# A change to a kernel

A Trainium2 kernel in raw Bass. Each change is traced through the code before it is run; then its result is given, and at the end why.

## The inputs

From the reference program:

~~~python
D_MODEL = 1024
BATCH = 1
SEQ = 512
DEPTH = 1
GRID_W = 64
CTX_LEN = 256
N_MIXERS = 4
EPS = 1e-6
N_MOD = 6
FNET_GROUPS = 4
FNET_GROUP_DIM = D_MODEL // FNET_GROUPS
NA_HEADS = 16
NA_HEAD_DIM = D_MODEL // NA_HEADS
NA_WIN_ROWS = 8
NA_WIN_COLS = 16
SG_CHUNK = 128
SG_GROUPS = 4
SG_DIM = D_MODEL
SG_GROUP_DIM = SG_DIM // SG_GROUPS
ATT_HEADS = 16
ATT_KV_HEADS = 4
ATT_GROUP = ATT_HEADS // ATT_KV_HEADS
ATT_HEAD_DIM = D_MODEL // ATT_HEADS
ATT_Q_BLOCK = 128
ROPE_THETA = 10000.0
FFN_DIM = 2816
FFN_CONV = 3
MIX_WIDTH = D_MODEL
RWKV_WIDTH = MIX_WIDTH // 2
POOL_WIDTH = MIX_WIDTH - RWKV_WIDTH
HEAD_SIZE = 64
N_HEADS = RWKV_WIDTH // HEAD_SIZE
D_DECAY_LORA = max(32, int(round(1.8 * RWKV_WIDTH ** 0.5 / 32)) * 32)
D_AAA_LORA = max(32, int(round(1.8 * RWKV_WIDTH ** 0.5 / 32)) * 32)
D_GATE_LORA = max(32, int(round(0.6 * RWKV_WIDTH ** 0.8 / 32)) * 32)
POOL_WINDOWS = (2, 4, 8, 16)
N_POOL_GROUPS = len(POOL_WINDOWS)
RWKV_COLS = sum(SPLIT_SIZES[:6])
def setup_inputs(seed=0):
    out = dict(first_inputs(seed))
    for name, value in second_inputs(seed + 1).items():
        if name != "x":
            out[name + "_2"] = value
    return out
def setup_inputs(seed=0):
    import zlib
    import numpy as np
    out = dict(_drawn_inputs(seed))
    spreads = {}
    factors = {'b_mod': 4.217,
     'g_norm_mix': 8.0,
     'g_norm_ffn': 7.515,
     'b_ffn_conv': 38.191,
     'w_lora_up_2': 7.835,
     'a0_2': 4.908,
     'ln_b_2': 8.0,
     'k_k_2': 3.08}
    for name, (base, spread) in spreads.items():
        noise = np.random.default_rng([zlib.crc32(name.encode()), seed]).standard_normal(out[name].shape)
        drawn = base * np.exp(spread * noise) if base else spread * noise
        out[name] = jnp.asarray(drawn.astype(out[name].dtype))
    for name, factor in factors.items():
        out[name] = (out[name] * factor).astype(out[name].dtype)
    return out
~~~

## The kernel

This version passes the check below. Parts that the changes do not touch are left out, as marked.

~~~python
from contextlib import ExitStack
import numpy as np
import concourse.bass as bass
from concourse import mybir
P = 128
T = 512
D = 1024
KT = D // P
F = 2816
FT = F // P
TT_ = T // P
FG = 256
NCOS = T // 2 + 2
NSIN = T // 2
NF = NCOS + NSIN
RW = 512
HS = 64
PAIRS = RW // P
CH = 64
NCH = T // CH
NCP = NCH // 2
EPS = 1e-6
GN_EPS = 64e-5
L2_EPS = 1e-12
KAPPA = float(np.exp(-0.5))
WINDOWS = (2, 4, 8, 16)
PADW = 16
LEVELS = (1, 2, 4, 8, 16, 32)
IN_STARTS_RW = [1536, 1600] + [s + P * p for p in range(PAIRS) for s in (512, 0, 1024)]
IN_STARTS = IN_STARTS_RW + [1696 + P * g for g in range(len(WINDOWS))]
U_DFT = 0
U_FNET = 1
# ... lines 33 to 36 left out
U_IN = U_DN1 + FT
U_OUT = U_IN + len(IN_STARTS)
U_UP2 = U_OUT + KT
U_DN2 = U_UP2 + 2 * FT
NU = U_DN2 + FT
RING = 4
AHEAD = 3
VEC = {}
NVEC = 0
# ... lines 46 to 51 left out
NCONST = 3 * P + len(WINDOWS) * PADW
NMASK = 4 * P + len(LEVELS) * P + P
INVERT = range(2, len(LEVELS) + 1)
LAST = len(LEVELS)
def fnet_bank(m):
    return 6 if m == 0 else (m - 1) % 4
class Buffers:
    def __init__(self, bank, MB, MK, planes, TT, T, U, X, AA, BT, KT, VT, MT, GH, S, RP, y, ysq, OV, sd):
        self.bank, self.MB, self.MK, self.planes, self.TT, self.T = bank, MB, MK, planes, TT, T
        self.U, self.X, self.AA, self.BT, self.KT, self.VT = U, X, AA, BT, KT, VT
        self.MT, self.GH, self.S, self.RP, self.y, self.ysq, self.OV, self.sd = MT, GH, S, RP, y, ysq, OV, sd
def _per_level(inner, outer):
    return [x.format(n=n) for n in INVERT for x in inner + (outer if n < LAST else [])]
PE_STEPS = (["tA", "tB", "tK", "tV"] + [f"L{i}" for i in range(NCP)] + [f"K{i}" for i in range(NCP)] + ["t1a", "t1b"]
# ... lines 66 to 68 left out
VE_STEPS = (["tB"] + [f"L{i}" for i in range(NCP)] + [f"K{i}" for i in range(NCP)] + ["D1a", "D1b", "t1b"]
            + _per_level(["D{n}a", "D{n}b"], ["t{n}b"])
            + ["GHb", "RP", "MTa", "MTb", "Na", "Nb"] + [f"S{c}" for c in range(1, NCH - 1)]
            + ["Y", "yc", "yn", "out"])
AC_STEPS = (["planes", "tA", "tK", "tV", "t1a"] + _per_level(["U{n}a", "U{n}b"], ["t{n}a"])
            + ["AV", "GHa", "OV", "sq", "sd", "affine"])
PO_STEPS = ["zero"] + [f"X{n}" for n in INVERT]
def at(steps, pair, name):
    return pair // 2 * len(steps) + steps.index(name) + 1
LAG = 14
def in_turns(pair_program, closing):
    def lane(q):
        for p in range(q, PAIRS, 2):
            yield from pair_program(p)
    even, odd, after_even = lane(0), lane(1), closing()
    for _ in range(LAG):
        next(even)
    for _ in even:
        next(odd)
    for _ in odd:
        next(after_even, None)
    for _ in after_even:
        pass
def build(nc, a_vec, a_const, a_mask, a_x, a_xt, a_cs, a_wmod, a_w, a_lora, a_pool, out):
    f32, f32r = mybir.dt.float32, mybir.dt.float32r
    ACT = mybir.ActivationFunctionType
    ALU = mybir.AluOpType
    MUL, ADD, SUB, MAX = ALU.mult, ALU.add, ALU.subtract, ALU.max
    with ExitStack() as ctx:
        lo_edge = (nc.sbuf_base + 63) // 64 * 64
        place = [lo_edge]
        def reserve(n_floats):
            o = place[0]
            place[0] += (4 * n_floats + 31) // 32 * 32
            return o
        def view(name, shape, offset, dt=f32):
            return nc.alloc_sbuf_tensor_at(name, shape, dt, offset=offset)
        def fresh(name, shape, dt=f32):
            return view(name, shape, reserve(int(np.prod(shape[1:]))), dt)
        raw = fresh("raw", [P, RING, D])
        o_whi, o_wlo = reserve(RING * D), reserve(RING * D)
# ... lines 110 to 112 left out
        o_act = reserve(2 * KT * T)
        act_hi = view("act_hi", [P, KT, T], o_act, f32r)
        act_lo = view("act_lo", [P, KT, T], o_act + 4 * KT * T, f32r)
        o_hid = reserve(2 * FT * T)
        hid_hi = view("hid_hi", [P, FT * T], o_hid, f32r)
        hid_lo = view("hid_lo", [P, FT * T], o_hid + 4 * FT * T, f32r)
        o_misc = reserve(3 * D)
        o_acc = reserve(D)
        sumsq = fresh("sumsq", [P, T])
        o_rstd = reserve(T)
        rstd = view("rstd", [P, T], o_rstd)
# ... lines 124 to 128 left out
        ident, ones, bones = const[:, 0:P], const[:, P:2 * P], const[:, 2 * P:3 * P]
        inv_count = const[:, 3 * P:]
# ... lines 131 to 133 left out
        def v(name, i=0, n=1):
            return vec[:, VEC[name] + i:VEC[name] + i + n]
        def mod(which, m):
            return mods[:, which * KT + m:which * KT + m + 1]
# ... lines 138 to 155 left out
        o_tb = o_misc + 4 * 4 * T
        def tiles(name, first, n=1):
            return view(name, [P, n, T], o_hid + 4 * T * first)
        rA, rR, rB, rK = (tiles(n, 4 * i, 4) for i, n in enumerate(("rA", "rR", "rB", "rK")))
        rV, rBonus, rG = tiles("rV", 16, 4), tiles("rBonus", 20, 4), tiles("rG", 24, 4)
        pooled = tiles("pooled", 28, 4)
        pk, sg, ag, cs, iv, nr, sq = (tiles(n, 32 + i) for i, n in enumerate(("pk", "sg", "ag", "cs", "iv", "nr", "sqk")))
        wa, gx, scan_mask = tiles("wa", 39), tiles("gx", 40), tiles("scan_mask", 41)
        pads = view("pads", [P, 2, T + 4], o_misc + 4 * T)
        diff = view("diff", [P, T], o_misc)
        lora = view("lora", [P, 2, RW], o_acc)
        g_lora = view("g_lora", [P, RW], o_tb)
        w_pool = view("w_pool", [P, len(WINDOWS), P], o_tb + 4 * T)
        pool_a = view("pool_a", [P, PADW + T], o_misc)
        pool_b = view("pool_b", [P, PADW + T], o_hid + 4 * T * 42)
        pool_c = view("pool_c", [P, PADW + T], o_hid + 4 * T * 32)
        pchunk = fresh("pchunk", [P, PAIRS, NCH])
        assert place[0] <= nc.sbuf_usable_end, (place[0], nc.sbuf_usable_end)
        act_out = view("act_out", [P, KT, T], o_act)
        def half_set(n, **places):
            def w(name, shape):
                return view(f"{name}{n}", shape, places[name])
            return Buffers(
                MB=w("MB", [P, NCP, 4, P]), MK=w("MK", [P, NCP, 4, P]), planes=w("planes", [P, NCP, 4, P]), TT=w("TT", [P, NCP, 2, P]),
                T=w("T", [P, NCP, 2, P]), U=w("U", [P, NCP, 2, P]), X=w("X", [P, NCP, 2, P]), AA=w("AA", [P, NCP, 2, P]),
                BT=w("BT", [P, T]), KT=w("KT", [P, T]), VT=w("VT", [P, T]),
                MT=view(f"MT{n}", [P, NCH, P], places["planes"]), GH=view(f"GH{n}", [P, 2, 2 * NCP, HS], places["planes"] + 8 * T),
                S=view(f"S{n}", [P, NCH, P], places["U"]), RP=view(f"RP{n}", [P, T], places["X"]),
                y=view(f"y{n}", [P, T], places["T"]), ysq=view(f"ysq{n}", [P, T], places["T"] + 4 * T),
                OV=view(f"OV{n}", [P, T], places["AA"]), sd=view(f"sd{n}", [P, T], places["AA"] + 4 * T), bank=4 * n)
        t4 = 4 * T
        sets = [half_set(0, MB=o_act, MK=o_act + 4 * t4, planes=o_act + 8 * t4, TT=o_hid + 32 * t4, T=o_hid + 34 * t4, U=o_hid + 36 * t4,
                         X=o_hid + 38 * t4, AA=o_hid + 40 * t4, BT=o_act + 12 * t4, KT=o_act + 13 * t4, VT=o_act + 14 * t4),
                half_set(1, MB=o_whi, MK=o_whi + 4 * t4, planes=o_wlo, TT=o_wlo + 6 * t4, T=o_wlo + 4 * t4, U=o_hid + 42 * t4,
                         X=o_misc, AA=o_misc + 2 * t4, BT=o_misc + 4 * t4, KT=o_act + 15 * t4, VT=o_rstd)]
        mask4 = sumsq
        mask_lv = view("mask_lv", [P, len(LEVELS) + 1, P], o_acc)
        mask_bd = mask_lv[:, len(LEVELS), :]
        ps = ctx.enter_context(nc.psum_tensor("ps", [P, 8, T], f32))
        sems = {}
        def sem(name):
            if name not in sems:
                sems[name] = ctx.enter_context(nc.semaphore(name))
            return sems[name]
# ... lines 200 to 205 left out
        tensor_step, vector_step, scalar_step, pool_step = ([sem(f"{e}_step{i}") for i in range(2)] for e in ("tensor", "vector", "scalar", "pool"))
        v_chain, a_chain = sem("v_chain"), sem("a_chain")
        block = ctx.enter_context(nc.Block())
        def step_waits(eng, p):
            def on(sems_, steps):
                return lambda name: eng.wait_ge(sems_[p % 2], at(steps, p, name))
            return on(tensor_step, PE_STEPS), on(vector_step, VE_STEPS), on(scalar_step, AC_STEPS), on(pool_step, PO_STEPS)
        def ffn_sems(s):
            return {n: sem(f"f{s}_{n}") for n in ("gate_read", "act_in", "silu", "val_read", "hid", "hid_hi", "hid_lo", "c1", "c2",
                                                  "down_tile", "x_new", "nx_hi", "nx_sq", "nx_lo", "nx_sum", "stat", "sd", "rstd")}
        @block.sync
        def _(sp):
            sp.dma_start(vec[:, :], a_vec).then_inc(sem("loaded_vec"), 16)
            for t in range(TT_):
                sp.dma_start(x_tok[:, t, :], a_x[t * P:(t + 1) * P, :]).then_inc(sem(f"loaded_x{t}"), 16)
            sp.dma_start(cs_raw[:, :, :], a_cs).then_inc(sem("loaded_cs"), 16)
            sp.dma_start(const[:, :], a_const).then_inc(sem("loaded_const"), 16)
            def load_unit(u, slot, turn):
                sp.dma_start(raw[:, slot, :], a_w[u]).then_inc(raw_full[slot], 16)
            def load_wm(i):
                if i >= 3:
                    sp.wait_ge(sem("wm_used"), i - 2)
                sp.dma_start(wm_ring[:, i % 3, :], a_wmod[i]).then_inc(wm_full[i % 3], 16)
            u = 0
            for i in range(6 * KT):
                load_wm(i)
                if i == 3:
                    sp.dma_start(xT[:, :, :], a_xt).then_inc(sem("loaded_xt"), 16)
                if i in (10, 16, 17, 18) or (i > 19 and i % 3 == 0):
                    if u >= RING:
                        sp.wait_ge(lo_done, u - RING + 1)
                    load_unit(u, u % RING, 0)
                    u += 1
            def load_through(first, last):
                n = first
                while n % RING and n < last:
                    sp.wait_ge(lo_done, n - RING + 1)
                    load_unit(n, n % RING, 0)
                    n += 1
                turns = (last - n) // RING
                if turns > 1:
                    with sp.Fori(0, turns) as i:
                        for j in range(RING):
                            sp.wait_ge(lo_done, i * RING + (n + j - RING + 1))
                            sp.dma_start(raw[:, j, :], a_w[bass.ds(i * RING + (n + j), 1)].rearrange("a p n -> p (a n)")).then_inc(raw_full[j], 16)
                    n += turns * RING
                while n < last:
                    sp.wait_ge(lo_done, n - RING + 1)
                    load_unit(n, n % RING, 0)
                    n += 1
            load_through(u, U_UP0 + 8)
            sp.wait_ge(sem("mod_mm"), 6)
            sp.dma_start(lora[:, :, :], a_lora[:, 0:2, :]).then_inc(sem("loaded_lora"), 16)
            sp.dma_start(g_lora[:, :], a_lora[:, 2, :]).then_inc(sem("loaded_lora"), 16)
            sp.dma_start(w_pool[:, :, :], a_pool).then_inc(sem("loaded_lora"), 16)
            load_through(U_UP0 + 8, U_OUT + 2)
            sp.wait_ge(sem("za_read"), PAIRS)
            sp.wait_ge(sem("in_read"), len(IN_STARTS))
            sp.dma_start(mask4[:, :], a_mask[:, 0:4 * P]).then_inc(sem("loaded_masks"), 16)
            sp.dma_start(mask_lv[:, :, :], a_mask[:, 4 * P:].rearrange("p (l t) -> p l t", t=P)).then_inc(sem("loaded_masks"), 16)
            load_through(U_OUT + 2, NU)
            for m in range(KT):
                sp.wait_ge(sem("y_out"), m + 1)
                sp.dma_start(out[m * P:(m + 1) * P, :], act_out[:, m, :]).then_inc(sem("stored"), 16)
            sp.wait_ge(sem("stored"), 16 * KT)
        @block.gpsimd
        def _(pool):
            def low(u, slot):
                pool.wait_ge(hi_done, u + 1)
                nc.gpsimd.tensor_tensor(w_lo[:, slot, :], raw[:, slot, :], w_hi[:, slot, :].bitcast(f32), SUB).then_inc(lo_done, 1)
            def low_through(first, last):
                assert first % RING == 0
                with pool.Fori(0, (last - first) // RING) as i:
                    for j in range(RING):
                        low(i * RING + (first + j), j)
                for u in range(first + (last - first) // RING * RING, last):
                    low(u, u % RING)
            low_through(0, U_OUT)
            u_next = U_OUT
            n_step = [0, 0]
            def pair(p):
                pe_did, ve_did, ac_did, _ = step_waits(pool, p)
                b = sets[p % 2]
                def did(name, ins):
                    n_step[p % 2] += 1
                    assert at(PO_STEPS, p, name) == n_step[p % 2]
                    ins.then_inc(pool_step[p % 2], 1)
                if p >= 2:
                    pool.wait_ge(vector_step[p % 2], at(VE_STEPS, p - 2, "out"))
                else:
                    pool.wait_ge(sem("in_done"), 1)
                if n_step[1 - p % 2]:
                    pool.wait_ge(pool_step[1 - p % 2], n_step[1 - p % 2])
                for h in range(2):
                    other = slice((1 - h) * HS, (2 - h) * HS)
                    for k in (0, 2):
                        ins = nc.gpsimd.memset(b.planes[other, :, k + h, :], 0.0)
                        if (h, k) != (1, 2):
                            n_chain[0] += 1
                            ins.then_inc(sem("pool_chain"), 1)
                            pool.wait_ge(sem("pool_chain"), n_chain[0])
                did("zero", ins)
                yield
                yield
                def joining(n):
                    if n == 2:
                        ve_did(f"L{NCP - 1}")
                    else:
                        pe_did(f"U{n - 1}b")
                    for c in range(NCP):
                        ins = nc.gpsimd.tensor_tensor(b.X[:, c, :, :], b.MB[:, c, 0:2, :], mask_lv[:, n - 1:n, :].to_broadcast([P, 2, P]), MUL)
                        if c < NCP - 1:
                            n_chain[0] += 1
                            ins.then_inc(sem("pool_chain"), 1)
                    did(f"X{n}", ins)
                joining(INVERT[0])
                yield
                for n in INVERT:
                    yield
                    if n < LAST:
                        joining(n + 1)
                        yield
                    yield
                for _ in range(4 + NCH + 4):
                    yield
            def closing():
                nonlocal u_next
                for waits in ((tensor_step, PE_STEPS, "GHb"), (tensor_step, PE_STEPS, f"S{NCH - 2}"), (tensor_step, PE_STEPS, f"S{NCH - 2}"), (vector_step, VE_STEPS, "out")):
                    steps, names, name = waits
                    yield
                    pool.wait_ge(steps[1], at(names, PAIRS - 1, name))
                    low(u_next, u_next % RING)
                    u_next += 1
            n_chain = [0]
            pool.wait_ge(sem("loaded_masks"), 32)
            in_turns(pair, closing)
            while u_next % RING:
# ... lines 343 to 346 left out
        def _(act):
            def after(s, n):
                act.wait_ge(s, n)
            def high(u, slot, turn, first=False):
                act.wait_ge(raw_full[slot], 16 * (turn + 1))
                if not first:
                    act.wait_ge(unit_used, u - RING + 1)
                nc.scalar.activation(w_hi[:, slot, :], raw[:, slot, :], ACT.Copy).then_inc(hi_done, 1)
            def high_n(u):
                if u < NU:
                    high(u, u % RING, u // RING, u < RING)
            n_chain = [0]
            def chain(ins):
                n_chain[0] += 1
                ins.then_inc(a_chain, 1)
                act.wait_ge(a_chain, n_chain[0])
            after(sem("loaded_vec"), 16)
            nc.scalar.activation(c_silu, v("c", 0, KT), ACT.Silu).then_inc(sem("c_silu"), 1)
# ... lines 365 to 368 left out
            after(sem("loaded_cs"), 16)
            nc.scalar.activation(cs_hi, cs_raw[:, :, :].rearrange("p a b -> p (a b)"), ACT.Copy).then_inc(sem("cs_hi"), 1)
            after(sem("x_rstd"), 1)
            for t in range(TT_):
                nc.scalar.activation(xn_hi[:, t * D:(t + 1) * D], x_tok[:, t, :], ACT.Copy, scale=x_ss[:, t:t + 1]).then_inc(sem("xn_hi"), 1)
            after(sem("cs_lo"), 1)
            for m in range(KT):
                b = 2 * (m % 3)
                after(sem("seq_mm"), m + 1)
                nc.scalar.activation(y_raw[:, m, 0:NCOS], ps[:, b, 0:NCOS], ACT.Copy).then_inc(sem("y_raw"), 1)
                nc.scalar.activation(y_raw[:, m, NCOS:NF], ps[:, b + 1, 0:NSIN], ACT.Copy).then_inc(sem("y_raw"), 1)
            for u in range(AHEAD):
# ... lines 381 to 391 left out
            def squares(s_new, s_sq, m, dst, ready=None):
                after(s_new, m + 1)
                if ready is not None:
                    after(*ready)
                nc.scalar.activation(dst, xT[:, m, :], ACT.Square).then_inc(s_sq, 1)
# ... lines 397 to 399 left out
            def root(s_stat, s_sd):
                after(s_stat, 1)
                nc.scalar.activation(rstd[:, :], ps[:, 6, :], ACT.Sqrt, bias=v("eps"), scale=1.0 / D).then_inc(s_sd, 1)
# ... lines 403 to 432 left out
            def b_conv(j):
                return vec[:, bass.ds(VEC["b_conv"] + j, 1)]
            def tap(k, j):
                return vec[:, bass.ds(VEC["conv"] + k * FT + j, 1)]
            def next_input(s, m, g):
                after(s["x_new"], m + 1)
                nc.scalar.activation(act_hi[:, m, :], xT[:, m, :], ACT.Copy, scale=v(g, m)).then_inc(s["nx_hi"], 1)
                nc.scalar.activation(sumsq[:, :] if m == 0 else sq_buf[:, m, :], xT[:, m, :], ACT.Square).then_inc(s["nx_sq"], 1)
# ... lines 441 to 458 left out
            for i in range(len(IN_STARTS)):
# ... lines 460 to 462 left out
                    after(sem("in_read"), 1)
                    nc.scalar.activation(wa[0:32, 0, :], wa[0:32, 0, :], ACT.Tanh).then_inc(sem("wa_ready"), 1)
                if i == 1:
                    after(sem("in_read"), 2)
                    nc.scalar.activation(gx[:, 0, :], gx[:, 0, :], ACT.Sigmoid).then_inc(sem("g_in"), 1)
                if 2 <= i < 2 + 3 * PAIRS and (i - 2) % 3 == 2:
# ... lines 469 to 474 left out
                    after(sem("in_read"), 3 + 3 * p)
# ... lines 476 to 482 left out
                    after(sem("g_mm"), p + 1)
                    nc.scalar.activation(rG[:, p, :], ps[:, 7, :], ACT.Copy).then_inc(sem("g_read"), 1)
            n_step = [0, 0]
            def pair(p):
                pe_did, ve_did, ac_did, po_did = step_waits(act, p)
                b = sets[p % 2]
                def did(name, ins):
                    n_step[p % 2] += 1
                    assert at(AC_STEPS, p, name) == n_step[p % 2], name
                    ins.then_inc(scalar_step[p % 2], 1)
                def copy(name, dst, bank, *pattern, **sizes):
                    pe_did(name)
                    src = ps[:, b.bank + bank, :]
                    did(name, nc.scalar.activation(dst, src.rearrange(*pattern, **sizes) if pattern else src, ACT.Copy))
                def squares_out(name, dst, half, bank):
                    copy(name, dst[:, slice(0, 2) if half == "a" else slice(2, 4), :, :], bank, "q (c h t) -> q c h t", c=2, h=2)
                po_did("zero")
                for k, src in ((0, rA), (2, rR)):
                    for h in range(2):
                        r = slice(h * HS, (h + 1) * HS)
                        ins = nc.scalar.activation(b.planes[r, :, k + h, :], src[r, p, :].rearrange("q (c t) -> q c t", t=P), ACT.Copy)
                        if (k, h) != (2, 1):
                            chain(ins)
                did("planes", ins)
                copy("tA", b.AA[:, :, :, 0:HS], 0, "q (c h k) -> q c h k", c=NCP, h=2)
                copy("tK", b.KT[:, :], 2)
                copy("tV", b.VT[:, :], 3)
                yield
                yield
                squares_out("t1a", b.T, "a", 0)
                yield
                for n in INVERT:
                    squares_out(f"U{n}a", b.U, "a", 2)
                    squares_out(f"U{n}b", b.U, "b", 3)
                    yield
                    yield
                    if n < LAST:
                        squares_out(f"t{n}a", b.T, "a", 2)
                        yield
                copy("AV", b.AA[:, :, :, HS:P], 2, "q (c h k) -> q c h k", c=NCP, h=2)
                yield
                copy("GHa", b.GH[:, :, 0:4, :], 0, "q (s g k) -> q g s k", s=4, g=2)
                yield
                copy("OV", b.OV[:, :], 2)
                yield
                yield
                for _ in range(1, NCH - 1):
                    yield
                yield
                ve_did("yc")
                did("sq", nc.scalar.activation(b.ysq[:, :], b.y[:, :], ACT.Square))
                yield
                pe_did("var")
                did("sd", nc.scalar.activation(b.sd[:, :], ps[:, b.bank + 1, :], ACT.Sqrt, bias=v("gn_eps"), scale=1.0 / HS))
                yield
                ve_did("yn")
                did("affine", nc.scalar.activation(b.y[:, :], b.y[:, :], ACT.Identity, bias=v("ln_b", p), scale=v("ln_w", p)))
                yield
            def mix_hi(p):
                nc.scalar.activation(act_hi[:, p, :], rG[:, p, :], ACT.Copy).then_inc(sem("mix_hi"), 1)
            def closing():
                act.wait_ge(vector_step[0], at(VE_STEPS, PAIRS - 2, "out"))
                mix_hi(0)
                yield
                act.wait_ge(vector_step[1], at(VE_STEPS, PAIRS - 3, "out"))
                mix_hi(1)
                yield
                mix_hi(2)
                yield
                for g in range(len(WINDOWS)):
                    after(sem("pool_mm"), g + 1)
                    nc.scalar.activation(act_hi[:, PAIRS + g, :], ps[:, g, :], ACT.Copy, scale=v("pool_scale", g)).then_inc(sem("pool_hi"), 1)
                    yield
                act.wait_ge(tensor_step[1], at(PE_STEPS, PAIRS - 1, "OV"))
                for u in range(U_OUT, U_OUT + AHEAD):
                    high_n(u)
                    yield
# ... lines 560 to 574 left out
        def _(ve):
            after = ve.wait_ge
            count = {}
            def chain(ins, name=None):
                s = v_chain if name is None else sem(name)
                count[name] = count.get(name, 0) + 1
                ins.then_inc(s, 1)
                ve.wait_ge(s, count[name])
            def tt(o, a, b, op, name=None):
                chain(nc.vector.tensor_tensor(o, a, b, op), name)
            def stt(o, a, s, b, op0, op1, name=None):
                chain(nc.vector.scalar_tensor_tensor(o, a, s, b, op0, op1), name)
            def tsc(o, a, s1, s2, op0, op1, name=None):
                chain(nc.vector.tensor_scalar(o, a, s1, s2, op0, op1), name)
# ... lines 589 to 596 left out
            def wm(i):
                vv, k = divmod(i, KT)
                after(wm_full[i % 3], 16 * (i // 3 + 1))
                if k == 0:
                    if vv:
                        after(sem("mod_mm"), vv)
                    tsc(mod_acc[:, :], wm_ring[:, i % 3, :], c_silu[:, 0:1], None, MUL, ALU.bypass, "wm_used")
                else:
                    stt(mod_acc[:, :], wm_ring[:, i % 3, :], c_silu[:, k:k + 1], mod_acc[:, :], MUL, ADD, "wm_used")
            def mod_out(vv):
                after(sem("mod_mm"), vv + 1)
                tt(mods[:, vv * KT:(vv + 1) * KT], ps[:, 7, vv * KT:(vv + 1) * KT], v("b_mod", vv * KT, KT), ADD, "mod_read")
# ... lines 609 to 622 left out
            def f_low(t):
                after(sem("f_hi"), t + 1)
                tt(act_lo[:, t, :], f_buf[:, t % 2, :], act_hi[:, t, :].bitcast(f32), SUB, "f_lo")
# ... lines 626 to 652 left out
            def inverse(s_sd, name):
                after(s_sd, 1)
                ve.wait_ge(s_sd, 1)
                chain(nc.vector.reciprocal(rstd[:, :], rstd[:, :]), name)
            inverse(sem("x0_sd"), "x0_rstd")
            def a_low(m):
                after(sem("a_hi"), m + 1)
                tt(act_lo[:, m, :], a_buf[:, m % 2, :], act_hi[:, m, :].bitcast(f32), SUB, "a_lo")
# ... lines 661 to 671 left out
                def tap(k, j):
                    return vec[:, bass.ds(VEC["conv"] + k * FT + j, 1)]
# ... lines 674 to 701 left out
                    ve.wait_ge(ffn_sems(0)["sd"], 1)
# ... lines 703 to 711 left out
                def low(m):
                    after(s["nx_hi"], m + 1)
                    stt(act_lo[:, m, :], xT[:, m, :], gains[:, m:m + 1], act_hi[:, m, :].bitcast(f32), MUL, SUB, f + "nx_lo")
# ... lines 715 to 747 left out
            tsc(one_minus_ka, v("k_a", 0, PAIRS), -1.0, 1.0, MUL, ADD)
            def shifted(i, dst):
                after(unit_used, U_IN + i + 1)
                pad = pads[:, i % 2, :]
                tt(pad[:, 1:T + 1], ps[:, i % 4, :], rstd[:, :], MUL)
                tt(diff[:, :], pad[:, 0:T], pad[:, 1:T + 1], SUB)
                stt(dst, diff[:, :], v("mu", i), pad[:, 1:T + 1], MUL, ADD, "in_read")
# ... lines 755 to 777 left out
                tt(rR[:, p, :], rR[:, p, :], cs[:, 0, :], MUL)
                after(sem("bonus_mm"), p + 1)
                tt(rBonus[:, p, :], ps[:, 6, :], rV[:, p, :], MUL, "prep")
            for b_ in (pool_a, pool_b, pool_c):
                chain(nc.vector.memset(b_[:, 0:PADW], 0.0))
            for g, win in enumerate(WINDOWS):
                i = 2 + 3 * PAIRS + g
                after(unit_used, U_IN + i + 1)
                tt(pool_a[:, PADW:], ps[:, i % 4, :], rstd[:, :], MUL, "in_read")
                src, k = pool_a, 1
                while k < win:
                    dst = pool_b if src is not pool_b else pool_c
                    chain(nc.vector.tensor_tensor(dst[:, PADW:], src[:, PADW:], src[:, PADW - k:PADW + T - k], ADD))
                    src, k = dst, 2 * k
                tt(pooled[:, g, 0:PADW], src[:, PADW:2 * PADW], inv_count[:, g * PADW:(g + 1) * PADW], MUL)
                tsc(pooled[:, g, PADW:], src[:, 2 * PADW:], 1.0 / win, None, MUL, ALU.bypass)
                tt(pooled[:, g, :], pooled[:, g, :], pool_a[:, PADW:], SUB, "pooled")
            after(unit_used, U_OUT)
            ve.sem_inc(sem("in_done"), 1)
            after(sem("loaded_masks"), 32)
            n_step = [0, 0]
            def pair(p):
                pe_did, ve_did, ac_did, po_did = step_waits(ve, p)
                b = sets[p % 2]
                def did(name, ins):
                    n_step[p % 2] += 1
                    assert at(VE_STEPS, p, name) == n_step[p % 2], name
                    ins.then_inc(vector_step[p % 2], 1)
                def bank(k, n=1):
                    return ps[:, b.bank + k, :]
                def bank4(k):
                    return bank(k).rearrange("q (c h t) -> q c h t", c=2, h=2)
                halves = (("a", slice(0, 2)), ("b", slice(2, 4)))
                pe_did("tB")
                did("tB", nc.vector.tensor_copy(b.BT[:, :], bank(1)))
                yield
                for k, M in (("L", b.MB), ("K", b.MK)):
                    for c in range(NCP):
                        pe_did(f"{k}{c}")
                        did(f"{k}{c}", nc.vector.tensor_tensor(M[:, c, :, :].rearrange("q h t -> q (h t)"), bank(c), mask4[:, :], MUL))
                ve_did(f"L{NCP - 1}")
                for half, c in halves:
                    chain(nc.vector.tensor_tensor(b.TT[:, c, :, :], b.MB[:, c, 0:2, :], mask_lv[:, 0:1, :].unsqueeze(1).to_broadcast([P, 2, 2, P]), MUL))
# ... lines 821 to 841 left out
                did("RP", nc.vector.tensor_tensor(b.RP[:, :], bank(3), rR[:, p, :], ADD))
# ... lines 843 to 848 left out
                for half, k, odd in (("a", 3, 0), ("b", 2, 1)):
                    pe_did(f"N{half}")
                    for c in range(odd, NCH, 2):
                        ins = nc.vector.scalar_tensor_tensor(b.S[:, c, :], bank(k)[:, (c // 2) * P:(c // 2 + 1) * P], pchunk[:, p, c:c + 1], mask_bd, MUL, MUL)
                        if c < NCH - 2 + odd:
                            ins.then_inc(sem("n_chain"), 1)
                    did(f"N{half}", ins)
                yield
# ... lines 857 to 878 left out
            def mix_lo(p):
                after(sem("mix_hi"), p + 1)
                tt(act_lo[:, p, :], rG[:, p, :], act_hi[:, p, :].bitcast(f32), SUB, "mix_lo")
            def pool_lo(g):
                after(sem("pool_hi"), g + 1)
                stt(act_lo[:, PAIRS + g, :], ps[:, g, :], v("pool_scale", g), act_hi[:, PAIRS + g, :].bitcast(f32), MUL, SUB, "pool_lo")
            def closing():
                for p in range(PAIRS - 1):
                    yield
                    mix_lo(p)
                for g in range(len(WINDOWS) - 1):
                    yield
                    pool_lo(g)
# ... lines 892 to 909 left out
        def _(pe):
            after = pe.wait_ge
            def three(o, wh, wl, xh, xl, start, stop):
                nc.tensor.matmul(o, wh, xh, start=start, stop=False)
                nc.tensor.matmul(o, wh, xl, start=False, stop=False)
                return nc.tensor.matmul(o, wl, xh, start=False, stop=stop)
            def blk(slot, b):
                return w_hi[:, slot, b * P:(b + 1) * P], w_lo[:, slot, b * P:(b + 1) * P]
            def mod_columns(vv):
                after(sem("wm_used"), KT * (vv + 1))
                for m in range(KT):
                    last = nc.tensor.matmul(ps[:, 7, vv * KT + m:vv * KT + m + 1], mod_acc[:, m * P:(m + 1) * P], ones[:, 0:1], start=True, stop=True)
                last.then_inc(sem("mod_mm"), 1)
# ... lines 923 to 951 left out
            def unit_by_output(u, slot, bank, ready=None):
                after(lo_done, u + 1)
                for k in range(KT):
                    if ready is not None:
                        after(ready, k + 1)
                    last = three(ps[:, bank, :], *blk(slot, k), act_hi[:, k, :], act_lo[:, k, :], k == 0, k == KT - 1)
                last.then_inc(unit_used, 1)
# ... lines 959 to 967 left out
            def stat(s_sum, n, s_stat, bank=6, sums=sumsq[:, :]):
                after(s_sum, n)
                nc.tensor.matmul(ps[:, bank, :], ones, sums, start=True, stop=True).then_inc(s_stat, 1)
# ... lines 971 to 989 left out
                def down(kt, u, slot, x, start, stop, signal=True):
                    after(lo_done, u + 1)
                    after(s["hid_lo"], kt + 1)
                    for m in range(KT):
                        last = three(ps[:, m, :], *blk(slot, m), hid_hi[:, x], hid_lo[:, x], start, stop)
                    last.then_inc(unit_used, 1)
# ... lines 996 to 1017 left out
            def mid_stats():
                after(s0["x_new"], KT)
                stat(s0["nx_sum"], KT - 1, s0["stat"])
                stat(sem("mid_sum"), KT - 1, sem("mid_stat"), 7, sq_mid[:, 0, :])
            ffn(1, U_UP1, U_DN1, s0["nx_lo"], mid_stats)
            def small_products(i):
# ... lines 1024 to 1036 left out
                if 2 <= i < 2 + 3 * PAIRS and (i - 2) % 3 == 2:
                    p = (i - 2) // 3
                    after(sem("sq_ready"), p + 1)
                    if p:
                        after(sem("prep"), p)
                    nc.tensor.matmul(ps[:, 6, :], bones, sq[:, 0, :], start=True, stop=True).then_inc(sem("ss_mm"), 1)
                if 5 <= i < 5 + 3 * PAIRS and (i - 5) % 3 == 1:
                    p = (i - 5) // 3
                    after(sem("rk_ready"), p + 1)
                    nc.tensor.matmul(ps[:, 6, :], bones, pk[:, 0, :], start=True, stop=True).then_inc(sem("bonus_mm"), 1)
            for i in range(len(IN_STARTS)):
                if i == 0:
                    after(s1["x_new"], KT)
                if i >= 4:
                    after(sem("in_read"), i - 3)
# ... lines 1052 to 1055 left out
            after(sem("in_done"), 1)
            n_step = [0, 0]
            def pair(p):
                _, ve_did, ac_did, po_did = step_waits(pe, p)
                b = sets[p % 2]
                def did(name, ins):
                    n_step[p % 2] += 1
                    assert at(PE_STEPS, p, name) == n_step[p % 2], name
                    ins.then_inc(tensor_step[p % 2], 1)
                def bank(k):
                    return ps[:, b.bank + k, :]
                if p >= 2:
                    pe.wait_ge(vector_step[p % 2], at(VE_STEPS, p - 2, "out"))
                for k, (name, src) in enumerate((("tA", rA), ("tB", rB), ("tK", rK), ("tV", rV))):
                    for c in range(NCP):
                        cols = slice(c * P, (c + 1) * P)
                        last = nc.tensor.transpose(bank(k)[:, cols], src[:, p, cols], ident)
                    did(name, last)
                yield
                ac_did("planes")
                ac_did("tV")
                ve_did("tB")
                for k, src in (("L", rB), ("K", rK)):
                    for c in range(NCP):
                        if k == "K":
                            ve_did(f"L{c}")
                        did(f"{k}{c}", nc.tensor.matmul(bank(c), src[:, p, c * P:(c + 1) * P], b.planes[:, c, :, :].rearrange("q h t -> q (h t)"), start=True, stop=True))
                yield
                def systems(half):
                    c0 = 0 if half == "a" else 2
                    return [(c, h, slice(((c - c0) * 2 + h) * P, ((c - c0) * 2 + h + 1) * P)) for c in (c0, c0 + 1) for h in range(2)]
                def flip(n, k0):
                    for k, half in enumerate("ab"):
                        ve_did(f"D{n}{half}")
                        for c, h, o in systems(half):
                            last = nc.tensor.transpose(bank(k0 + k)[:, o], b.TT[:, c, h, :], ident)
                        did(f"t{n}{half}", last)
# ... lines 1093 to 1170 left out
                yield
                yield
            def closing():
                pe.wait_ge(vector_step[0], at(VE_STEPS, PAIRS - 2, "out"))
                for g in range(len(WINDOWS)):
                    nc.tensor.matmul(ps[:, g, :], w_pool[:, g, :], pooled[:, g, :], start=True, stop=True).then_inc(sem("pool_mm"), 1)
                    yield
            in_turns(pair, closing)
# ... lines 1179 to 1195 left out
def _columns(a):
    return np.asarray(a).reshape(-1, P).T
def _by_output(w):
    return w.reshape(KT, P, -1, P).transpose(2, 1, 0, 3).reshape(-1, P, D)
# ... lines 1200 to 1210 left out
    inv = np.stack([1.0 / np.minimum(np.arange(PADW) + 1, w) for w in WINDOWS]).reshape(1, -1).repeat(P, 0)
# ... lines 1212 to 1218 left out
def kernel(**inputs):
# ... lines 1220 to 1233 left out
    def gated(a, b):
        return np.stack([_by_output(a), _by_output(b)], 1).reshape(-1, P, D)
# ... lines 1236 to 1254 left out
    args = [nc.dram_tensor(k, a.shape, mybir.dt.from_np(a.dtype), kind="ExternalInput").ap() for k, a in arrays.items()]
    result = nc.dram_tensor("result", (D, T), mybir.dt.float32, kind="ExternalOutput").ap()
# ... lines 1257 to 1260 left out
~~~

## The check

Each version is built for the chip and then run in the instruction-level simulator with its race detector on. The run must end, and the outputs must be finite and agree with the reference within bounds. A version can fail by a data race, a semaphore race, a deadlock, NaN or inf, wrong values, a read of memory that it has not written, or a refusal by the build. The simulator fills memory that was never written with NaN and refuses most reads of bytes that still belong to an earlier tile.

## Change 1, to the kernel above

~~~diff
--- before.py
+++ after.py
@@ -56,8 +56,8 @@
 def fnet_bank(m):
     return 6 if m == 0 else (m - 1) % 4
 class Buffers:
-    def __init__(self, bank, MB, MK, planes, TT, T, U, X, AA, BT, KT, VT, MT, GH, S, RP, y, ysq, OV, sd):
-        self.bank, self.MB, self.MK, self.planes, self.TT, self.T = bank, MB, MK, planes, TT, T
+    def __init__(self, bank, MB, MK, TT, T, U, X, AA, BT, KT, VT, MT, GH, S, RP, y, ysq, OV, sd):
+        self.bank, self.MB, self.MK, self.TT, self.T = bank, MB, MK, TT, T
         self.U, self.X, self.AA, self.BT, self.KT, self.VT = U, X, AA, BT, KT, VT
         self.MT, self.GH, self.S, self.RP, self.y, self.ysq, self.OV, self.sd = MT, GH, S, RP, y, ysq, OV, sd
 def _per_level(inner, outer):
@@ -70,9 +70,9 @@
             + _per_level(["D{n}a", "D{n}b"], ["t{n}b"])
             + ["GHb", "RP", "MTa", "MTb", "Na", "Nb"] + [f"S{c}" for c in range(1, NCH - 1)]
             + ["Y", "yc", "yn", "out"])
-AC_STEPS = (["planes", "tA", "tK", "tV", "t1a"] + _per_level(["U{n}a", "U{n}b"], ["t{n}a"])
+AC_STEPS = (["tA", "tK", "tV", "t1a"] + _per_level(["U{n}a", "U{n}b"], ["t{n}a"])
             + ["AV", "GHa", "OV", "sq", "sd", "affine"])
-PO_STEPS = ["zero"] + [f"X{n}" for n in INVERT]
+PO_STEPS = [f"X{n}" for n in INVERT]
 def at(steps, pair, name):
     return pair // 2 * len(steps) + steps.index(name) + 1
 LAG = 14
@@ -156,7 +156,9 @@
         o_tb = o_misc + 4 * 4 * T
         def tiles(name, first, n=1):
             return view(name, [P, n, T], o_hid + 4 * T * first)
-        rA, rR, rB, rK = (tiles(n, 4 * i, 4) for i, n in enumerate(("rA", "rR", "rB", "rK")))
+        rAR = view("rAR", [P, 2, PAIRS, T], o_hid)
+        rA, rR = rAR[:, 0, :, :], rAR[:, 1, :, :]
+        rB, rK = tiles("rB", 8, 4), tiles("rK", 12, 4)
         rV, rBonus, rG = tiles("rV", 16, 4), tiles("rBonus", 20, 4), tiles("rG", 24, 4)
         pooled = tiles("pooled", 28, 4)
         pk, sg, ag, cs, iv, nr, sq = (tiles(n, 32 + i) for i, n in enumerate(("pk", "sg", "ag", "cs", "iv", "nr", "sqk")))
@@ -166,9 +168,8 @@
         lora = view("lora", [P, 2, RW], o_acc)
         g_lora = view("g_lora", [P, RW], o_tb)
         w_pool = view("w_pool", [P, len(WINDOWS), P], o_tb + 4 * T)
-        pool_a = view("pool_a", [P, PADW + T], o_misc)
         pool_b = view("pool_b", [P, PADW + T], o_hid + 4 * T * 42)
-        pool_c = view("pool_c", [P, PADW + T], o_hid + 4 * T * 32)
+        pool_c = view("pool_c", [P, PADW + T], o_misc)
         pchunk = fresh("pchunk", [P, PAIRS, NCH])
         assert place[0] <= nc.sbuf_usable_end, (place[0], nc.sbuf_usable_end)
         act_out = view("act_out", [P, KT, T], o_act)
@@ -176,19 +177,20 @@
             def w(name, shape):
                 return view(f"{name}{n}", shape, places[name])
             return Buffers(
-                MB=w("MB", [P, NCP, 4, P]), MK=w("MK", [P, NCP, 4, P]), planes=w("planes", [P, NCP, 4, P]), TT=w("TT", [P, NCP, 2, P]),
+                MB=w("MB", [P, NCP, 4, P]), MK=w("MK", [P, NCP, 4, P]), TT=w("TT", [P, NCP, 2, P]),
                 T=w("T", [P, NCP, 2, P]), U=w("U", [P, NCP, 2, P]), X=w("X", [P, NCP, 2, P]), AA=w("AA", [P, NCP, 2, P]),
                 BT=w("BT", [P, T]), KT=w("KT", [P, T]), VT=w("VT", [P, T]),
-                MT=view(f"MT{n}", [P, NCH, P], places["planes"]), GH=view(f"GH{n}", [P, 2, 2 * NCP, HS], places["planes"] + 8 * T),
+                MT=w("MT", [P, NCH, P]), GH=w("GH", [P, 2, 2 * NCP, HS]),
                 S=view(f"S{n}", [P, NCH, P], places["U"]), RP=view(f"RP{n}", [P, T], places["X"]),
                 y=view(f"y{n}", [P, T], places["T"]), ysq=view(f"ysq{n}", [P, T], places["T"] + 4 * T),
                 OV=view(f"OV{n}", [P, T], places["AA"]), sd=view(f"sd{n}", [P, T], places["AA"] + 4 * T), bank=4 * n)
         t4 = 4 * T
-        sets = [half_set(0, MB=o_act, MK=o_act + 4 * t4, planes=o_act + 8 * t4, TT=o_hid + 32 * t4, T=o_hid + 34 * t4, U=o_hid + 36 * t4,
+        sets = [half_set(0, MB=o_act, MK=o_act + 4 * t4, MT=o_act + 8 * t4, GH=o_act + 10 * t4, TT=o_hid + 32 * t4, T=o_hid + 34 * t4, U=o_hid + 36 * t4,
                          X=o_hid + 38 * t4, AA=o_hid + 40 * t4, BT=o_act + 12 * t4, KT=o_act + 13 * t4, VT=o_act + 14 * t4),
-                half_set(1, MB=o_whi, MK=o_whi + 4 * t4, planes=o_wlo, TT=o_wlo + 6 * t4, T=o_wlo + 4 * t4, U=o_hid + 42 * t4,
+                half_set(1, MB=o_whi, MK=o_whi + 4 * t4, MT=o_wlo, GH=o_wlo + 2 * t4, TT=o_wlo + 6 * t4, T=o_wlo + 4 * t4, U=o_hid + 42 * t4,
                          X=o_misc, AA=o_misc + 2 * t4, BT=o_misc + 4 * t4, KT=o_act + 15 * t4, VT=o_rstd)]
         mask4 = sumsq
+        mask2 = sumsq.rearrange("p (k t) -> p k t", t=P)[:, 1:3, :]
         mask_lv = view("mask_lv", [P, len(LEVELS) + 1, P], o_acc)
         mask_bd = mask_lv[:, len(LEVELS), :]
         ps = ctx.enter_context(nc.psum_tensor("ps", [P, 8, T], f32))
@@ -260,7 +262,7 @@
             sp.dma_start(w_pool[:, :, :], a_pool).then_inc(sem("loaded_lora"), 16)
             load_through(U_UP0 + 8, U_OUT + 2)
             sp.wait_ge(sem("za_read"), PAIRS)
-            sp.wait_ge(sem("in_read"), len(IN_STARTS))
+            sp.wait_ge(ffn_sems(1)["stat"], 1)
             sp.dma_start(mask4[:, :], a_mask[:, 0:4 * P]).then_inc(sem("loaded_masks"), 16)
             sp.dma_start(mask_lv[:, :, :], a_mask[:, 4 * P:].rearrange("p (l t) -> p l t", t=P)).then_inc(sem("loaded_masks"), 16)
             load_through(U_OUT + 2, NU)
@@ -282,6 +284,33 @@
                     low(u, u % RING)
             low_through(0, U_OUT)
             u_next = U_OUT
+            def pooling(g, win):
+                def step(ins):
+                    n_chain[0] += 1
+                    ins.then_inc(sem("pool_chain"), 1)
+                    pool.wait_ge(sem("pool_chain"), n_chain[0])
+                x = pooled[:, g, :]
+                pool.wait_ge(sem("in_read"), 2 + 3 * PAIRS + g + 1)
+                step(nc.gpsimd.tensor_tensor(pool_b[:, PADW:PADW + 1], x[:, 0:1], ones[:, 0:1], MUL))
+                step(nc.gpsimd.tensor_tensor(pool_b[:, PADW + 1:], x[:, 1:T], x[:, 0:T - 1], ADD))
+                src, k = pool_b, 2
+                while k < win:
+                    dst = pool_b if src is not pool_b else pool_c
+                    step(nc.gpsimd.tensor_tensor(dst[:, PADW:], src[:, PADW:], src[:, PADW - k:PADW + T - k], ADD))
+                    src, k = dst, 2 * k
+                inv = inv_count[:, g * PADW:(g + 1) * PADW]
+                step(nc.gpsimd.tensor_tensor(src[:, PADW:2 * PADW], src[:, PADW:2 * PADW], inv, MUL))
+                step(nc.gpsimd.tensor_tensor(src[:, 2 * PADW:], src[:, 2 * PADW:], inv[:, PADW - 1:PADW].to_broadcast([P, T - PADW]), MUL))
+                nc.gpsimd.tensor_tensor(x, src[:, PADW:], x, SUB).then_inc(sem("pooled"), 1)
+                pool.wait_ge(sem("pooled"), g + 1)
+            n_chain = [0]
+            pool.wait_ge(sem("in_read"), 2 + 3 * PAIRS)
+            for b_ in (pool_b, pool_c):
+                n_chain[0] += 1
+                nc.gpsimd.memset(b_[:, 0:PADW], 0.0).then_inc(sem("pool_chain"), 1)
+                pool.wait_ge(sem("pool_chain"), n_chain[0])
+            for g, win in enumerate(WINDOWS):
+                pooling(g, win)
             n_step = [0, 0]
             def pair(p):
                 pe_did, ve_did, ac_did, _ = step_waits(pool, p)
@@ -290,21 +319,6 @@
                     n_step[p % 2] += 1
                     assert at(PO_STEPS, p, name) == n_step[p % 2]
                     ins.then_inc(pool_step[p % 2], 1)
-                if p >= 2:
-                    pool.wait_ge(vector_step[p % 2], at(VE_STEPS, p - 2, "out"))
-                else:
-                    pool.wait_ge(sem("in_done"), 1)
-                if n_step[1 - p % 2]:
-                    pool.wait_ge(pool_step[1 - p % 2], n_step[1 - p % 2])
-                for h in range(2):
-                    other = slice((1 - h) * HS, (2 - h) * HS)
-                    for k in (0, 2):
-                        ins = nc.gpsimd.memset(b.planes[other, :, k + h, :], 0.0)
-                        if (h, k) != (1, 2):
-                            n_chain[0] += 1
-                            ins.then_inc(sem("pool_chain"), 1)
-                            pool.wait_ge(sem("pool_chain"), n_chain[0])
-                did("zero", ins)
                 yield
                 yield
                 def joining(n):
@@ -336,7 +350,6 @@
                     pool.wait_ge(steps[1], at(names, PAIRS - 1, name))
                     low(u_next, u_next % RING)
                     u_next += 1
-            n_chain = [0]
             pool.wait_ge(sem("loaded_masks"), 32)
             in_turns(pair, closing)
             while u_next % RING:
@@ -496,14 +509,6 @@
                     did(name, nc.scalar.activation(dst, src.rearrange(*pattern, **sizes) if pattern else src, ACT.Copy))
                 def squares_out(name, dst, half, bank):
                     copy(name, dst[:, slice(0, 2) if half == "a" else slice(2, 4), :, :], bank, "q (c h t) -> q c h t", c=2, h=2)
-                po_did("zero")
-                for k, src in ((0, rA), (2, rR)):
-                    for h in range(2):
-                        r = slice(h * HS, (h + 1) * HS)
-                        ins = nc.scalar.activation(b.planes[r, :, k + h, :], src[r, p, :].rearrange("q (c t) -> q c t", t=P), ACT.Copy)
-                        if (k, h) != (2, 1):
-                            chain(ins)
-                did("planes", ins)
                 copy("tA", b.AA[:, :, :, 0:HS], 0, "q (c h k) -> q c h k", c=NCP, h=2)
                 copy("tK", b.KT[:, :], 2)
                 copy("tV", b.VT[:, :], 3)
@@ -778,20 +783,10 @@
                 tt(rR[:, p, :], rR[:, p, :], cs[:, 0, :], MUL)
                 after(sem("bonus_mm"), p + 1)
                 tt(rBonus[:, p, :], ps[:, 6, :], rV[:, p, :], MUL, "prep")
-            for b_ in (pool_a, pool_b, pool_c):
-                chain(nc.vector.memset(b_[:, 0:PADW], 0.0))
-            for g, win in enumerate(WINDOWS):
+            for g in range(len(WINDOWS)):
                 i = 2 + 3 * PAIRS + g
                 after(unit_used, U_IN + i + 1)
-                tt(pool_a[:, PADW:], ps[:, i % 4, :], rstd[:, :], MUL, "in_read")
-                src, k = pool_a, 1
-                while k < win:
-                    dst = pool_b if src is not pool_b else pool_c
-                    chain(nc.vector.tensor_tensor(dst[:, PADW:], src[:, PADW:], src[:, PADW - k:PADW + T - k], ADD))
-                    src, k = dst, 2 * k
-                tt(pooled[:, g, 0:PADW], src[:, PADW:2 * PADW], inv_count[:, g * PADW:(g + 1) * PADW], MUL)
-                tsc(pooled[:, g, PADW:], src[:, 2 * PADW:], 1.0 / win, None, MUL, ALU.bypass)
-                tt(pooled[:, g, :], pooled[:, g, :], pool_a[:, PADW:], SUB, "pooled")
+                tt(pooled[:, g, :], ps[:, i % 4, :], rstd[:, :], MUL, "in_read")
             after(unit_used, U_OUT)
             ve.sem_inc(sem("in_done"), 1)
             after(sem("loaded_masks"), 32)
@@ -812,9 +807,10 @@
                 did("tB", nc.vector.tensor_copy(b.BT[:, :], bank(1)))
                 yield
                 for k, M in (("L", b.MB), ("K", b.MK)):
-                    for c in range(NCP):
-                        pe_did(f"{k}{c}")
-                        did(f"{k}{c}", nc.vector.tensor_tensor(M[:, c, :, :].rearrange("q h t -> q (h t)"), bank(c), mask4[:, :], MUL))
+                    for i in range(NCP):
+                        c0, h = i // 2 * 2, i % 2
+                        pe_did(f"{k}{i}")
+                        did(f"{k}{i}", nc.vector.tensor_tensor(M[:, c0:c0 + 2, h:4:2, :], bank4(i), mask2.unsqueeze(1).to_broadcast([P, 2, 2, P]), MUL))
                 ve_did(f"L{NCP - 1}")
                 for half, c in halves:
                     chain(nc.vector.tensor_tensor(b.TT[:, c, :, :], b.MB[:, c, 0:2, :], mask_lv[:, 0:1, :].unsqueeze(1).to_broadcast([P, 2, 2, P]), MUL))
@@ -1072,14 +1068,20 @@
                         last = nc.tensor.transpose(bank(k)[:, cols], src[:, p, cols], ident)
                     did(name, last)
                 yield
-                ac_did("planes")
-                ac_did("tV")
-                ve_did("tB")
                 for k, src in (("L", rB), ("K", rK)):
-                    for c in range(NCP):
+                    for i in range(NCP):
+                        c0, h = i // 2 * 2, i % 2
+                        r = slice(h * HS, (h + 1) * HS)
                         if k == "K":
-                            ve_did(f"L{c}")
-                        did(f"{k}{c}", nc.tensor.matmul(bank(c), src[:, p, c * P:(c + 1) * P], b.planes[:, c, :, :].rearrange("q h t -> q (h t)"), start=True, stop=True))
+                            ve_did(f"L{i}")
+                        elif i == 1:
+                            ve_did("tB")
+                        else:
+                            ac_did({0: "tA", 2: "tK", 3: "tV"}[i])
+                        for c in (c0, c0 + 1):
+                            cols = slice(c * P, (c + 1) * P)
+                            last = nc.tensor.matmul(bank(i)[:, (c - c0) * 2 * P:(c - c0 + 1) * 2 * P], src[r, p, cols], rAR[r, :, p, cols], start=True, stop=True)
+                        did(f"{k}{i}", last)
                 yield
                 def systems(half):
                     c0 = 0 if half == "a" else 2
@@ -1171,6 +1173,7 @@
                 yield
                 yield
             def closing():
+                after(sem("pooled"), len(WINDOWS))
                 pe.wait_ge(vector_step[0], at(VE_STEPS, PAIRS - 2, "out"))
                 for g in range(len(WINDOWS)):
                     nc.tensor.matmul(ps[:, g, :], w_pool[:, g, :], pooled[:, g, :], start=True, stop=True).then_inc(sem("pool_mm"), 1)
~~~

### Trace

1. Hunks in order.
- `Buffers`, `AC_STEPS`, `PO_STEPS`: `planes` and the steps "planes" and "zero" go.
- Views: `rAR` [P,2,4,512] at o_hid replaces `rA`, `rR`; `pool_a` goes; `pool_c` moves to o_misc.
- `half_set`: MT and GH get explicit addresses; `mask2` is blocks 1 and 2 of `sumsq`.
- Sync: the mask DMA waits on f1_stat instead of all of `in_read`.
- Pool: gains `pooling`; loses the zeroing and its three waits; `n_chain` moves up.
- Scalar: the plane copies go.
- Vector: pooling shrinks to one product per g; L and K masking is regrouped.
- Tensor: L and K become two K=64 matmuls per bank; `closing` waits on "pooled".

2. Addresses. With t4 = 4*T = 2048 bytes, old MT was at planes and old GH at planes + 8*T = planes + 2*t4. New set 0 has o_act+8*t4 and +10*t4; new set 1 has o_wlo and +2*t4. These are identical. `rAR` spans 8*t4 from o_hid, first half rA and second half rR, where tiles 0..3 and 4..7 stood; rB stays at tile 8 and rK at 12. No reservation grows.

3. Are the new L/K products the old ones? Old plane k+h held A (k=0) or R (k=2) on head h's 64 rows and zeros on the others. Now i=0 gives c0=0, h=0, rows 0:64; i=1 gives c0=0, h=1, rows 64:128; i=3 gives c0=2, h=1. For c=c0 the output is columns 0:256 of bank i, for c=c0+1 columns 256:512. The moving operand `rAR[r, :, p, cols]` streams A then R, 2*128=256 columns. Contracting only rows r equals contracting with the zeros. `bank4(i)` reads [c, A/R, t], and `M[:, c0:c0+2, h:4:2, :]` addresses planes h and h+2, for h=1 planes 1 and 3. The placement agrees.

4. The masks. Plane order is A0, A1, R0, R1, and `[:, 1:3, :]` selects the masks of A1 and R0. They serve both heads if the mask repeats per head. The mask contents are left out; a causal mask that depends on A or R and not on head is the reading consistent with one 4-block mask for all pairs. The broadcast shape [P,2,2,P] matches the bank and the output and has three free dimensions, as the existing TT product has.

5. Can PE row tiles collide? The Trainium skill's page "PSUM — Partial Sum Buffer" says TensorE writes from different row tiles of one tiling mode into one bank × quadrant raise a collision. Bank 0 gets only rows 0:64, bank 1 only 64:128, bank 2 rows 0:64, bank 3 rows 64:128. The two matmuls of one bank share h, so one row tile. Full-height transposes used these banks before, but L0 waits for "tA", L1 for Vector's "tB", L2 for "tK", L3 for "tV", each meaning that the transpose completed and its bank was read. K{i} waits for `ve_did(f"L{i}")`. `start=True` on the second matmul clears the bits over the whole bank, but nothing accumulates there, and data stays. That grouping by h is what keeps it clean.

6. Consumers of M. A single L{i} now fills half of two chunks. Could a reader wait for too few? TT waits for `L{NCP - 1}`, and Pool's X2 waits for the same. MK's readers lie in left-out tensor lines; every one after t1a follows Vector's D1, which the Vector program issues after K3, in the engine's strict FIFO.

7. The removed waits. "zero" waited for in_done, or for "out" of p-2. Scalar's first copy now waits for tA; PE issues tA after `after(sem("in_done"), 1)` and, for p>=2, after "out" of p-2, so AA, KT and VT are protected. Pool's first write is X2, after Vector's L3, which needs PE's L3 and comes behind "out" of p-2 in the Vector lane. The removed wait on the other parity's `pool_step` ordered the other lane's earlier Pool steps before the zeroing memsets. The memsets are gone, and no `pool_chain` wait remains after pooling. Step counts: "planes" and "zero" leave both the lists and the `did` calls. PE's dependence on planes is replaced by reads of `rAR`, finished by Vector before `sem_inc(sem("in_done"), 1)`.

8. Pooling on Pool, arithmetic. `pool_b[16]` is x0*1; `pool_b[17:]` is x[t]+x[t-1]: window 2. For win=2 the loop is skipped. For win=4, pool_c = pool_b plus its shift by 2. For win=16: pool_c (shift 2), pool_b (4), pool_c (8). No dst equals its src. The largest shift reads from column 8, inside the zeroed 16. `inv[:, 15:16]` is 1/min(16, w) = 1/w. The last line is average minus x, as before. `ones` is the column summer of `mod_columns`, so its entries are 1; the const load precedes in_read through PE's use of it.

9. Pool ordering. Each `step` waits for its own `pool_chain` count. "pooled" is incremented and waited for per g before pool_b is rewritten. Vector's product for g is i=14+g and raises in_read to 15+g; Pool waits for 2+12+g+1 = 15+g. Vector does not touch `pooled` afterwards.

10. Earlier scratch use. `pool_c` covers floats 0..527 of o_misc: all of `diff` and 16 floats of pads[0]. `shifted` last uses pads[0] at i=12 and `diff` at i=13, whose final instruction carries in_read 14, and Pool waits for `2 + 3 * PAIRS` = 14 before the memsets. Preparation still runs, but its tiles are 32..41, while pool_b begins at tile 42. That is why pool_c had to leave tile 32. Views in the left-out lines 138 to 155 cannot be checked. Later, U of set 1 covers pool_b, and X of set 1 covers pool_c. X is written by Pool itself after the "pooled" wait; Scalar's U2 needs PE, which presumably consumes X2, Pool's later instruction. The consuming line is left out (partly left out: pair).

11. Earlier masks. `mask4` overwrites `sumsq`, whose reader is the f1 stat matmul; Sync waits for exactly that increment, though the call raising f1_stat is left out (ffn, small_products). `mask_lv` overwrites `lora`, and the wait for `za_read` >= 4 remains in front. Does `za_read` cover both lora products? Its increment is left out; it was placed there alongside in_read, and its name covers both.

12. Cycles. Pooling waits for in_read 14 to 18, needing PE's last input units, needing lo_done up to U_OUT. `low_through(0, U_OUT)` stands before pooling on Pool. Vector needs only PE for i=14..17. Nothing there waits for a Pool step, so no cycle. PE's `closing` waits for "pooled" 4, reached before any X2.

13. Operand legality. Every Pool operand is in SBUF. The lhsT and rhs start together at partition 0 or 64. The fp32 output of 256 columns fits a bank. What remains is builder form: a 3-D rhs against a 2-D output, and `sumsq.rearrange` on a handle; the element counts agree (2*128 = 256), and a tensor's own `rearrange` is an offered form.

14. Weighing. No printed line yields a fault. The riskiest new access is Pool's memset of pool_c over `diff` during preparation, closed by `pool.wait_ge(sem("in_read"), 2 + 3 * PAIRS)`. Residual risk sits in the builder's view of the 3-D rhs and in the left-out f1_stat and za_read lines. The forecast is a pass.

Verdict before the run: it passes the check (chance of passing: 80 in 100).

### Result

The version passed the check.

## Why change 1 passed

A near version read memory that it had not written, or went out of bounds:

~~~text
RuntimeError: Attempt to read data for sbuf tensor rAR_81 (id: 38) accessed memory that's potentially conflicting with
  - rA_77 (line 105, 
~~~

From that version to this one:

~~~diff
--- before.py
+++ after.py
@@ -157,6 +157,7 @@
         def tiles(name, first, n=1):
             return view(name, [P, n, T], o_hid + 4 * T * first)
-        rA, rR, rB, rK = (tiles(n, 4 * i, 4) for i, n in enumerate(("rA", "rR", "rB", "rK")))
-        rAR = view("rAR", [P, 2, 4, T], o_hid)
+        rAR = view("rAR", [P, 2, PAIRS, T], o_hid)
+        rA, rR = rAR[:, 0, :, :], rAR[:, 1, :, :]
+        rB, rK = tiles("rB", 8, 4), tiles("rK", 12, 4)
         rV, rBonus, rG = tiles("rV", 16, 4), tiles("rBonus", 20, 4), tiles("rG", 24, 4)
         pooled = tiles("pooled", 28, 4)
~~~

The place that broke in the near version is the naming of the bytes at `o_hid`. There `rA`, `rR`, `rB`, `rK` were still separate views made by `tiles`, and a second view, `rAR = view("rAR", [P, 2, 4, T], o_hid)`, was laid over the first two. The preparation wrote under `rA` and `rR` (Vector's write of `rR` is printed, the writes of `rA` are left out); the new matmul read `rAR[r, :, p, cols]`. The simulator refused: reading `rAR_81` "accessed memory that's potentially conflicting with" `rA_77`. The addresses were right; the bytes belonged to another tensor by name.

In this version no separate `rA` or `rR` tensor lies there (`hid_hi`, of the FFN, also begins at `o_hid`): `rA, rR = rAR[:, 0, :, :], rAR[:, 1, :, :]` are slices of `rAR`. Every write through `rA` or `rR` is a write to `rAR`, so the matmul reads bytes its own tensor wrote. `rB` and `rK` keep tiles 8 and 12; `rB` begins just past the 8 tiles of `rAR`.

The rule, that bytes be read through the tensor that wrote them, comes from the message and the stated check, not from a skill page. On a chip the two layouts name the same bytes, so the near version's failure would likely do no harm there (not run).

The regrouping by head also holds: both matmuls of one bank use the same rows `r`, so two row tiles do not write one bank unordered.

The trace in hindsight. The forecast was right, but the deciding rule was passed over. Step 2 checked only addresses: "first half rA and second half rR, where tiles 0..3 and 4..7 stood". It did not ask under which tensor name the bytes are written, and step 14 named pool_c as the riskiest access instead. Step 8's "the const load precedes in_read through PE's use of it" rests on `mod_columns` reading `ones`; its wait on the load is not printed.

Step 3's "`bank4(i)` reads [c, A/R, t]" and step 5's row-tile grouping recount correctly. Steps 4, 6, 10 and 11 rested on left-out lines: mask contents, MK's and X's readers, f1_stat and za_read. The pass settles them for the simulator, along with step 13's operand form. No false number was found.

To carry over. When a change adds one wide view over bytes that other views write, check that writers and readers go through the same allocated tensor, not merely the same addresses.
